# Layers of gated recurrence, attention, retention and feed-forward blocks on 512 tokens

A Trainium2 kernel in raw Bass, and a series of changes to it. Each change is traced through the code, then its result is given.

The kernel keeps 512 tokens of 1024 features in `acc` and carries them through the even layer, the odd attention layer, and further recurrence, retention and feed-forward blocks. SP loads weight pieces into three slots of `w_raw`; ScalarE and VectorE split each piece into a high and a low part, and the semaphores `loaded`, `rounded` and `split` of the slot pass it on until the PE uses it. Every engine has a `Progress` counter, `do` returns a token for each instruction, and `note` stores tokens under a name so that a later `wait` can order the reuse of a buffer or a PSUM bank. The even layer runs three trips of a hardware loop and one more body after it. In each of these rounds Pool also builds a part of the next layer's modulation from six pieces that pass through the three slots of `ada_raw`.

## The inputs

The reference program's inputs, by name, type and shape:

~~~text
x: float32 [1, 512, 1024]
c: float32 [1, 1024]
norm_g: float32 [2, 1024]
ada_w: float32 [2, 1024, 3072]
ada_b: float32 [2, 3072]
hgrn_lb: float32 [3, 512]
even_w_in: float32 [1, 1024, 3072]
hgrn_onorm_g: float32 [1, 512]
pool_w: float32 [1, 4, 128, 128]
pool_scale: float32 [1, 512]
even_w_out: float32 [1, 1024, 1024]
odd_w_in: float32 [1, 1024, 4112]
fox_b_f: float32 [1, 16]
fox_qnorm_g: float32 [1, 64]
fox_knorm_g: float32 [1, 64]
odd_w_out: float32 [1, 1024, 1024]
ffn_w_in_2: float32 [2, 2, 1024, 5632]
ffn_w_out_2: float32 [2, 2, 2816, 1024]
ln_g_2: float32 [2, 3, 1024]
ln_b_2: float32 [2, 3, 1024]
gla_w_in_2: float32 [1, 1024, 3088]
gla_w_gate_2: float32 [1, 16, 512]
gla_b_gate_2: float32 [1, 512]
gla_norm_g_2: float32 [1, 256]
gla_w_out_2: float32 [1, 1024, 1024]
ret_w_in_2: float32 [1, 1024, 6144]
ret_norm_g_2: float32 [1, 512]
ret_w_out_2: float32 [1, 2048, 1024]
ssd_w_in_2: float32 [0, 1024, 5152]
ssd_conv_w_2: float32 [0, 4, 3072]
ssd_conv_b_2: float32 [0, 3072]
ssd_dt_bias_2: float32 [0, 32]
ssd_a_log_2: float32 [0, 32]
ssd_d_2: float32 [0, 32]
ssd_norm_g_2: float32 [0, 2048]
ssd_w_out_2: float32 [0, 2048, 1024]
~~~

## The kernel

This version passes the check below. Parts that the changes do not touch are left out, as marked.

~~~python
from collections import defaultdict
from contextlib import ExitStack, contextmanager
import numpy as np
import concourse.bass as bass
from concourse import mybir
F32 = mybir.dt.float32
F32R = mybir.dt.float32r
I32 = mybir.dt.int32
ALU = mybir.AluOpType
ACT = mybir.ActivationFunctionType
AX = mybir.AxisListType.X
P = 128
T = 512
NT = T // P
D = 1024
KD = D // P
PIECE = 2048
SLOTS = 3
DFF = 2816
NH = 4
FOX_H = 16
DH = 64
EPS = 1e-6
LN_EPS = 1e-5
ALPHA = 4.0 ** 0.25
NEG = -1e30
CREDIT = 512
LEVELS = (1, 2, 4, 8, 16, 32, 64)
def _columns():
    at, out = 0, {}
    for name, n in (("ident", P), ("ones", P), ("block_ones", P), ("level", P * len(LEVELS)),
                    ("chunk_causal", P), ("causal_add", P), ("reset128", T), ("reset64", T),
                    ("pool_on", 16), ("pool_w", 4), ("pool_head", 64)):
        out[name] = (at, n)
        at += n
    return out, at
COLS, NCOLS = _columns()
def constant_tables():
    c = np.zeros((P, NCOLS), np.float32)
    def put(name, a):
        c[:, COLS[name][0]:COLS[name][0] + COLS[name][1]] = a
# ... lines 42 to 67 left out
    def __init__(self, prog, value, loop):
        self.prog, self.value, self.loop = prog, value, loop
class Progress:
    def __init__(self, k, name, eng, inc=1, credit=0):
        self.k, self.name, self.eng, self.inc = k, name, eng, inc
        self.sem = k.sem("s_" + name)
        self.n = credit
        self.seen = {}
        k.progs.append(self)
    def wait(self, *tokens):
        for t in tokens:
            if isinstance(t, str):
                self.k.wait_noted(self, t)
            elif isinstance(t, (list, tuple)):
                self.wait(*t)
            elif t is not None:
                self.k.wait_token(self, t)
class Kernel:
    def __init__(self, nc, ctx, counts):
        self.nc, self.ctx, self.counts = nc, ctx, counts
        self.loop, self.progs, self.noted, self.found = None, [], {}, {}
    def sem(self, name):
        return self.ctx.enter_context(self.nc.semaphore(name))
    def wait_token(self, me, t):
        L = self.loop
# ... lines 93 to 121 left out
    def prog(self, name):
        return next(p for p in self.progs if p.name == name)
    @contextmanager
    def rounds(self, name, n, pieces):
        L = Loop(self, name, n, pieces)
        with self.nc.Fori(0, n) as i:
            L.i = i
            self.loop = L
            yield i
            self.loop = None
        L.end()
        self.weights.end_loop(n, pieces)
class Loop:
    def __init__(self, k, name, n, pieces):
        self.k, self.name, self.n, self.pieces = k, name, n, pieces
        known = k.counts.get(name)
        self.dry = known is None
        self.pers = {} if self.dry else known["per"]
        self.last = {} if self.dry else known["last"]
        self.start = defaultdict(int, {p.name: p.n for p in k.progs})
    def per(self, prog):
        return self.pers.get(prog.name, 0)
# ... lines 144 to 153 left out
class Weights:
    def __init__(self, k, raw, hi, lo):
        self.k, self.raw, self.hi, self.lo = k, raw, hi, lo
        self.loaded = [k.sem(f"s_loaded{s}") for s in range(SLOTS)]
        self.rounded = [k.sem(f"s_rounded{s}") for s in range(SLOTS)]
        self.split = [k.sem(f"s_split{s}") for s in range(SLOTS)]
        for s in range(SLOTS):
            k.nc.vector.sem_inc(self.split[s], 1)
        self.n = {what: [0] * SLOTS for what in ("load", "convert", "use")}
    def number(self, what, s, k=1, plus=0):
        L, n = self.k.loop, self.n[what][s]
        if L is None:
            return n * k + plus
        return L.i * (L.pieces.count(s) * k) + (n * k + plus)
    def end_loop(self, n, pieces):
        for what in self.n:
            for s in range(SLOTS):
                self.n[what][s] += (n - 1) * pieces.count(s)
    def load(self, s, halves):
        self.n["load"][s] += 1
        sp = self.k.nc.sync
        sp.wait_ge(self.split[s], self.number("load", s))
        for dst, src in halves:
            sp.dma_start(dst, src).then_inc(self.loaded[s], 16)
    def convert(self, s, gate=None):
        self.n["convert"][s] += 1
        k, nc = self.k, self.k.nc
        if gate is None:
            nc.scalar.wait_ge(self.loaded[s], self.number("convert", s, k=32))
        else:
            nc.gpsimd.wait_ge(self.loaded[s], self.number("convert", s, k=32))
            po = k.prog("pool")
            po.wait("gate")
            raw = self.raw[:, s, :].rearrange("p (c n) -> p c n", n=D)
            ins = nc.gpsimd.tensor_tensor(raw, raw, gate.unsqueeze(1).broadcast_to((P, 2, D)), ALU.mult)
# ... lines 189 to 191 left out
        k.prog("act").wait(f"used{s}")
        nc.scalar.activation(self.hi[:, s, :], self.raw[:, s, :], ACT.Copy).then_inc(self.rounded[s], 1)
        nc.vector.wait_ge(self.rounded[s], self.number("convert", s))
        nc.vector.tensor_tensor(self.lo[:, s, :], self.raw[:, s, :], self.hi[:, s, :].bitcast(F32),
                                ALU.subtract).then_inc(self.split[s], 1)
    def use(self, s):
        self.n["use"][s] += 1
        self.k.nc.tensor.wait_ge(self.split[s], self.number("use", s, plus=1))
def build(nc, a, counts):
    with ExitStack() as ctx:
        k = Kernel(nc, ctx, counts)
        emit(nc, ctx, k, a)
        return k.found
def emit(nc, ctx, k, a):
    def sb(name, shape, dt=F32, c=ctx):
        return c.enter_context(nc.sbuf_tensor(name, shape, dt))
    psum = ctx.enter_context(nc.psum_tensor("psum", [P, 8, T], F32))
# ... lines 209 to 221 left out
    stat = sb("stat", [P, NT, 24])
    def const(name, lo=0, n=None):
        at, size = COLS[name]
        return consts[:, at + lo:at + lo + (size - lo if n is None else n)]
    ident, ones = const("ident"), const("ones")
    PE = Progress(k, "pe", nc.tensor, credit=CREDIT)
    SC = Progress(k, "act", nc.scalar, credit=CREDIT)
    VE = Progress(k, "dve", nc.vector, credit=CREDIT)
    PO = Progress(k, "pool", nc.gpsimd, credit=CREDIT)
    SP = Progress(k, "sp", nc.sync)
    for e in (PE, SC, VE, PO):
        e.eng.sem_inc(e.sem, CREDIT)
    W = k.weights = Weights(k, w_raw, w_hi, w_lo)
    def do(e, ins, note=None):
        ins.then_inc(e.sem, e.inc)
        e.n += e.inc
        t = Token(e, e.n, k.loop)
        if note:
            k.noted[note] = [t]
        return t
    def note(name, *tokens):
        k.noted[name] = [t for t in tokens if t is not None]
    queues = {}
    def dma(name, out, in_, eng=None):
        if name not in queues:
            queues[name] = Progress(k, "dma_" + name, eng or nc.gpsimd, inc=16)
        q = queues[name]
        return do(q, q.eng.dma_start(out, in_))
    def act(out, in_, func, *waits, **kw):
        SC.wait(*waits)
        return do(SC, nc.scalar.activation(out, in_, func, **kw))
    def tt(out, x, y, op, *waits, e=VE):
        e.wait(*waits)
        return do(e, e.eng.tensor_tensor(out, x, y, op))
    def ts(out, x, s1, s2, op0, op1, *waits, e=VE):
        e.wait(*waits)
        if s2 is None:
            return do(e, e.eng.tensor_scalar(out, x, s1, None, op0))
        return do(e, e.eng.tensor_scalar(out, x, s1, s2, op0, op1))
    def stt(out, x, s, y, op0, op1, *waits):
        VE.wait(*waits)
        return do(VE, nc.vector.scalar_tensor_tensor(out, x, s, y, op0, op1))
    def recip(out, x, *waits):
        VE.wait(*waits)
        return do(VE, nc.vector.reciprocal(out, x))
    def enter_scratch():
        for e in (SC, VE, PO):
            e.wait("scratch")
    def wait_apart(*tokens):
        VE.wait(*tokens, "spare")
        do(VE, nc.vector.memset(spare[:], 0.0), "spare")
    mult, add, sub = ALU.mult, ALU.add, ALU.subtract
    def three(out, ws, wl, xs, xl, first, last):
        nc.tensor.matmul(out, ws, xs, start=first, stop=False)
        nc.tensor.matmul(out, ws, xl, start=False, stop=False)
        return nc.tensor.matmul(out, wl, xs, start=False, stop=last)
    def project(s, c, b, last=True):
        PE.wait(f"bank{b}", "h7")
        for kk in range(KD):
            w = slice(kk * 256 + c * P, kk * 256 + (c + 1) * P)
            ins = three(bank[b][:], w_hi[:, s, w], w_lo[:, s, w], h_hi[:, kk, :], h_lo[:, kk, :],
                        kk == 0, kk == KD - 1)
        if last:
            return do(PE, ins, f"used{s}")
        return do(PE, ins)
# ... lines 287 to 299 left out
    def project_pair(s, b0, b1):
        for _ in project_steps(s, b0, b1):
            pass
        return k.noted["project"][0]
    def project_tokens(s, banks, c0=0, n=256, last=True):
        per = T // n
        done = []
        for t in range(NT):
            b = banks[t // per]
            if t % per == 0:
                PE.wait(f"bank{b}", "h7")
            o = bank[b][:, (t % per) * n:(t % per + 1) * n]
            for kk in range(KD):
# ... lines 313 to 321 left out
        return done
    def split_oh(c, value, *waits, hi=oh_hi, lo=oh_lo, free="oh"):
        t1 = act(hi[:, c, :], value, ACT.Copy, free, *waits)
        t2 = tt(lo[:, c, :], value, hi[:, c, :].bitcast(F32), sub, t1)
        return t2
    def out_step(s, ready, scale=1.0, order=(0, 1), hi=oh_hi, lo=oh_lo, free="oh", then=None):
        outs = [(t, n) for t in range(NT) for n in range(2)]
        def part(j, c, first, last):
            t, n = outs[j]
            b = 4 + j % 4
            x, w = slice(t * P, (t + 1) * P), slice(c * D + n * T, c * D + (n + 1) * T)
            nc.tensor.matmul(bank[b][:], hi[:, c, x], w_hi[:, s, w], start=first, stop=False)
            nc.tensor.matmul(bank[b][:], lo[:, c, x], w_hi[:, s, w], start=False, stop=False)
            return nc.tensor.matmul(bank[b][:], hi[:, c, x], w_lo[:, s, w], start=False, stop=last)
        def evacuate(j, done):
            t, n = outs[j]
            b = 4 + j % 4
            dst = acc[:, t, n * T:(n + 1) * T]
            e = stt(dst, bank[b][:], scale, dst, mult, add, done, "acc")
            note(f"bank{b}", e)
            return e
# ... lines 343 to 350 left out
        for j in range(8):
            if j >= 4:
                PE.wait(f"bank{4 + j % 4}")
                part(j, order[0], True, False)
            ins = part(j, order[1], False, True)
            if j == 7:
                done = do(PE, ins, f"used{s}")
# ... lines 358 to 361 left out
            if then and j % 2 == 1:
                then.tile(j // 2, last)
# ... lines 364 to 366 left out
    def wview(s, n=256):
        return w_raw[:, s, :].rearrange("p (k n) -> p k n", n=n)
    def load_columns(s, m, cols):
        v = m.rearrange("(k p) n -> p k n", p=P)
        W.load(s, [(wview(s)[:, :, c * P:(c + 1) * P], v[:, :, bass.ds(cols[c], P)]) for c in range(2)])
    def load_wide(s, m, col):
        v = m.rearrange("(k p) n -> p k n", p=P)
        W.load(s, [(wview(s)[:, c * 4:c * 4 + 4, :], v[:, c * 4:c * 4 + 4, bass.ds(col, 256)]) for c in range(2)])
    def load_rows(s, m, rows):
        W.load(s, [(w_raw[:, s, c * D:(c + 1) * D], m[bass.ds(rows[c], P), :]) for c in range(2)])
    def sigmoid_part(tmp, x, *waits):
        t = act(tmp, x, ACT.Exp, *waits, scale=-1.0)
        t = ts(tmp, tmp, 1.0, None, add, None, t)
        return recip(tmp, tmp, t)
    t_x = dma("x", acc[:], a["x"].rearrange("b (t p) d -> p (b t) d", p=P))
    k.noted["acc"] = [t_x]
    vrow = val[:, 0, 0:2 * P].rearrange("p (g n) -> p g n", n=P)
    ve_t = do(VE, nc.vector.memset(vrow, 0.0))
    do(PO, nc.gpsimd.memset(eps[:, 0:1], EPS))
    do(PO, nc.gpsimd.memset(eps[:, 1:2], LN_EPS))
# ... lines 387 to 393 left out
    for name, src, n in (
# ... lines 395 to 401 left out
            ("gla_g", a["gla_norm_g_2"].rearrange("l (j p) -> (l j) p", p=P), 2)):
        t_v = dma("vec", vrow[at:at + n, 0, :], src, nc.sync)
        vec[name] = at
        at += n
    for name, src in (("qnorm", a["fox_qnorm_g"]), ("knorm", a["fox_knorm_g"])):
        for half in range(2):
            t_v = dma("vec", vrow[at:at + 1, 0, half * DH:(half + 1) * DH], src, nc.sync)
        vec[name] = at
        at += 1
    assert at <= P
    t_v = dma("vec", vrow[0:48, 1, :], a["ln_g_2"].rearrange("l m (j p) -> (l m j) p", p=P), nc.sync)
    t_v = dma("vec", vrow[48:96, 1, :], a["ln_b_2"].rearrange("l m (j p) -> (l m j) p", p=P), nc.sync)
    fb = sb("fox_b", [FOX_H, 1])
    t_fb = dma("vec", fb[:], a["fox_b_f"].rearrange("a h -> h a"), nc.sync)
    narrow_raw = sb("narrow_raw", [P, 2, KD, 16])
    for n, m in enumerate((a["odd_w_in"][0][:, 4096:4112], a["gla_w_in_2"][0][:, 3072:3088])):
        t_narrow = dma("narrow", narrow_raw[:, n, :, :], m.rearrange("(k p) n -> p k n", p=P), nc.sync)
    t_consts = dma("consts", consts[:], a["consts"], nc.scalar)
    for e in (SC, VE, PE):
        e.wait(t_fb, t_consts)
    for g in range(2):
        t_tr = do(PE, nc.tensor.transpose(bank[0][:, g * P:(g + 1) * P], vrow[:, g, :], ident))
    SC.wait(t_tr)
    t_vc = act(vcol[:].rearrange("p g n -> p (g n)"), bank[0][:, 0:2 * P], ACT.Copy)
    note("bank0", t_vc)
    def vc(name, j, n=1, g=0):
        return vcol[:, g, bass.ds(vec[name] + j, n)]
    lbt = sb("lbt", [P, 12])
    lb, oml = sb("lb", [P, 4]), sb("oml", [P, 4])
# ... lines 431 to 433 left out
    for r in range(3):
        t = tt(lbt[:, 4 * r:4 * r + 4], x[r], lb[:], sub, t)
    t = act(lbt[:], lbt[:], ACT.Exp, t)
    t = tt(lb[:], lbt[:, 0:4], lbt[:, 4:8], add, t)
# ... lines 438 to 441 left out
    cond = sb("cond", [P, 8])
    sg = sb("sg", [P, 8])
    t = sigmoid_part(sg[:], vc("c", 0, 8))
    t_cond = tt(cond[:], vc("c", 0, 8), sg[:], mult, t)
    mod = sb("mod", [P, 2, 24])
    first = ctx.enter_context(ExitStack())
    gate = sb("gate", [P, D], c=first)
    AR = 3
    ada_buf = ctx.enter_context(ExitStack())
    ada_loaded = [k.sem(f"s_ada_loaded{r}") for r in range(AR)]
    ada_sum = val[:, 2:4, :].rearrange("p a (j n) -> p (a j) n", n=P)
    def ada_load(i, j):
        r = j % AR
        SP.wait(f"ada{r}")
        nc.sync.dma_start(ada_raw[:, r, :].rearrange("p (k n) -> p k n", n=P),
                          a["ada_w"][1].rearrange("(k p) n -> p k n", p=P)[:, :, bass.ds(i * 768 + j * P, P)]
                          ).then_inc(ada_loaded[r], 16)
    def ada_piece(i, j):
        r = j % AR
        nc.gpsimd.wait_ge(ada_loaded[r], i * 32 + 16 * (j // AR + 1))
        w = ada_raw[:, r, :]
        t = tt(w.rearrange("p (k n) -> p k n", n=P), w.rearrange("p (k n) -> p k n", n=P),
               cond[:].unsqueeze(2).broadcast_to((P, KD, P)), mult, "ada_sum", e=PO)
        t = tt(w[:, 0:512], w[:, 0:512], w[:, 512:1024], add, t, e=PO)
        t = tt(w[:, 0:256], w[:, 0:256], w[:, 256:512], add, t, e=PO)
        t = tt(ada_sum[:, j, :], w[:, 0:P], w[:, P:2 * P], add, t, e=PO)
        note(f"ada{r}", t)
        if j + AR < 6:
            ada_load(i, j + AR)
        return t
    def ada_columns(i, b, ready):
        PE.wait(ready, f"bank{b}")
        for j in range(6):
            ins = nc.tensor.matmul(bank[b][:, j:j + 1], ada_sum[:, j, :], ones[:, 0:1], start=True, stop=True)
        t = do(PE, ins, "ada_sum")
        t = tt(mod[:, 1, bass.ds(i * 6, 6)], bank[b][:, 0:6], vc("ada_b", 24 + i * 6, 6), add, t)
        note(f"bank{b}", t)
        note("mod", t)
    even_w, odd_w = a["even_w_in"][0], a["odd_w_in"][0]
    diag4 = val[:, 3, :].rearrange("p (t n) -> p t n", n=P)
    class Boundary:
        def __init__(self, gain, shift, by_diag=False):
            self.gain, self.shift, self.by_diag = gain, shift, by_diag
            self.ready = [None] * NT
        def tile(self, t, ready):
            self.ready[t] = ready
        def features(self):
            lo4, hi4 = range(4), range(4, KD)
            order = ((0, lo4), (1, lo4), (0, hi4), (1, hi4), (2, lo4), (2, hi4), (3, lo4), (3, hi4))
            for t, chunks in order:
                PE.wait(self.ready[t])
                rhs = diag4[:, t, :] if self.by_diag else ident
                for j in chunks:
                    if t == 0:
                        PE.wait(f"bank{j}")
                    o, x = bank[j][:, t * P:(t + 1) * P], acc[:, t, j * P:(j + 1) * P]
                    if self.by_diag:
                        ins = nc.tensor.matmul(o, x, rhs, start=True, stop=True)
                    else:
                        ins = nc.tensor.transpose(o, x, rhs)
                done = do(PE, ins)
                if t == 3 and chunks is lo4:
                    done4 = done
            note("transposed", done)
            if self.by_diag:
                note("val3", done)
            g, b = self.gain, self.shift
            def parts(j):
                d = done4 if j < 4 else done
                x, v = bank[j][:], val[:, j % 4, :]
                if j % 2 == 0:
                    hi = act(h_hi[:, j, :], x, ACT.Identity, d, scale=g[:, j:j + 1], bias=b[:, j:j + 1])
                    f = act(v, x, ACT.Identity, f"val{j % 4}", scale=g[:, j:j + 1], bias=b[:, j:j + 1])
                else:
                    f = ts(v, x, g[:, j:j + 1], b[:, j:j + 1], mult, add, d, f"val{j % 4}")
                    hi = act(h_hi[:, j, :], v, ACT.Copy, f)
                note(f"bank{j}", f)
                return hi, f
            made = [parts(0)]
            for j in range(KD):
                if j + 1 < KD:
                    made.append(parts(j + 1))
                hi, f = made[j]
                t = tt(h_lo[:, j, :], val[:, j % 4, :], h_hi[:, j, :].bitcast(F32), sub, hi, f)
                note(f"val{j % 4}", t)
                note(f"h{j}", t)
            self.rest()
        def rest(self):
            pass
    class Modulated(Boundary):
        def __init__(self, l):
            t = ts(col8[:, 0, :], mod[:, l, 8:16], 1.0, None, add, None, "mod", "col8")
            self.cols = tt(col8[:, 0, :], col8[:, 0, :], vc("norm_g", l * 8, 8), mult, t)
            SC.wait(self.cols)
            super().__init__(col8[:, 0, :], mod[:, l, 0:8], by_diag=True)
        def tile(self, t, ready):
            x = stat[:, t, 0:1]
            r = act(val[:, 0:2, :], acc[:, t, :].rearrange("p (a b) -> p a b", a=2), ACT.Square, ready,
                    "val0", "val1", accum_out=x)
            note("val0", r)
            note("val1", r)
            r = act(x, x, ACT.Ln, r, scale=1.0 / D, bias=eps[:, 0:1])
            r = act(x, x, ACT.Exp, r, scale=-0.5)
            self.ready[t] = ts(diag4[:, t, :], ident, x, None, mult, None, r, "transposed")
    def spread_gate(l):
        v = val[:, 0:2, :].rearrange("p a (j n) -> p (a j) n", n=P)
        t = tt(v, ident.unsqueeze(1).broadcast_to((P, KD, P)),
               mod[:, l, 16:24].unsqueeze(2).broadcast_to((P, KD, P)), mult, "mod", "val0", "val1", "val2", "val3")
        for c in range(2):
            PE.wait(t, f"bank{c}")
            tp = do(PE, nc.tensor.matmul(bank[c][:], ones, val[:, c, :], start=True, stop=True))
            note(f"val{c}", tp)
            t_g = act(gate[:, c * T:(c + 1) * T], bank[c][:], ACT.Copy, tp, "gate")
            note(f"bank{c}", t_g)
        note("gate", t_g)
    with ExitStack() as c2:
        NP = 3 * D // 256
        RING = 5
        first_w, first_sum = sb("ada_first", [P, RING, KD * 256], c=c2), sb("first_sum", [P, RING, 256], c=c2)
        w0 = a["ada_w"][0].rearrange("(k p) n -> p k n", p=P)
        def fetch(n):
            SP.wait(f"ada_free{n % RING}")
            note(f"arrived{n}", dma(f"ada_first{n % RING}", first_w[:, n % RING, :].rearrange("p (k n) -> p k n", n=256),
                                    w0[:, :, n * 256:(n + 1) * 256], nc.sync))
        for n in range(RING):
            fetch(n)
        def first_columns(n0, n1, b):
            for n in range(n0, n1):
                x, w = first_sum[:, n % RING, :], first_w[:, n % RING, :]
                VE.wait(f"arrived{n}", f"first_sum{n % RING}")
                t = ts(x, w[:, 0:256], cond[:, 0:1], None, mult, None, t_cond)
                for kk in range(1, KD):
                    t = stt(x, w[:, kk * 256:(kk + 1) * 256], cond[:, kk:kk + 1], x, mult, add, t)
                note(f"ada_free{n % RING}", t)
                if n + RING < NP:
                    fetch(n + RING)
                PE.wait(t, f"bank{b}")
                for c in range(2):
                    ins = nc.tensor.matmul(bank[b][:, 2 * n + c:2 * n + c + 1], x[:, c * P:(c + 1) * P],
                                           ones[:, 0:1], start=True, stop=True)
                t = do(PE, ins, f"first_sum{n % RING}")
            cols = slice(2 * n0, 2 * n1)
            t = tt(mod[:, 0, cols], bank[b][:, cols], vc("ada_b", 2 * n0, 2 * (n1 - n0)), add, t)
            note(f"bank{b}", t)
            note("mod", t)
            return t
        for e in (SC, VE, PE):
            e.wait(t_x)
        first_columns(0, 2 * NP // 3, 7)
        start = Modulated(0)
        for t in range(NT):
            start.tile(t, None)
        start.features()
        first_columns(2 * NP // 3, NP, 0)
        spread_gate(0)
    note("scratch", *k.noted["h7"], *k.noted["gate"])
    ada_raw = sb("ada_raw", [P, AR, 1024], c=ada_buf)
    PO.wait(t_cond)
    def cross_tiles(q0, kend, edge, ex, ST, vw, b0, b1, *waits):
        t1 = ts(ex[:, 0, :], q0[:, 2 * P:3 * P], edge[:, 1:2], None, mult, None, *waits)
        t2 = ts(ex[:, 1, :], q0[:, 3 * P:4 * P], edge[:, 2:3], None, mult, None)
        t3 = ts(ex[:, 2, :], ex[:, 1, :], edge[:, 1:2], None, mult, None, t2)
        PE.wait(t3, f"bank{b0}", f"bank{b1}")
        for n, (b, o, j, rhs) in enumerate(((b0, 0, 0, q0[:, P:2 * P]), (b0, 1, 0, ex[:, 0, :]), (b0, 2, 0, ex[:, 2, :]),
                             (b1, 0, 1, q0[:, 2 * P:3 * P]), (b1, 1, 1, ex[:, 1, :]),
                             (b1, 2, 2, q0[:, 3 * P:4 * P]))):
            t = do(PE, nc.tensor.matmul(bank[b][:, o * P:(o + 1) * P], kend[:, j * P:(j + 1) * P],
                                        rhs, start=True, stop=True))
        note("cross", t)
        u1 = act(ST[:, P:T], bank[b0][:, 0:3 * P], ACT.Copy, t, "pv")
        u2 = act(ST[:, 640 + P:640 + 3 * P], bank[b1][:, 0:2 * P], ACT.Copy)
        u3 = act(ST[:, 1280 + P:1280 + 2 * P], bank[b1][:, 2 * P:3 * P], ACT.Copy)
        note(f"bank{b0}", u1)
        note(f"bank{b1}", u3)
        return u3
    def diag_scores(kk, qq, b, *waits):
        PE.wait(f"bank{b}", *waits)
        for j in range(NT):
            t = nc.tensor.matmul(bank[b][:, j * P:(j + 1) * P], kk[:, j * P:(j + 1) * P],
                                 qq[:, j * P:(j + 1) * P], start=True, stop=True)
        return do(PE, t)
    def keep_diag(ST, mask, b, t):
        diag = ST.rearrange("p (j x) -> p j x", x=640)[:, :, 0:P]
        m = mask.bitcast(I32).unsqueeze(1).broadcast_to((P, NT, P))
        wait_apart(t, "diag")
        u = do(VE, nc.vector.copy_predicated(diag, m, bank[b][:].rearrange("p (j x) -> p j x", x=P)))
        note(f"bank{b}", u)
        note("diag", u)
        return u
    def masked_diag(ST, mask, kk, qq, b, *waits):
        t = diag_scores(kk, qq, b, *waits)
        return t, keep_diag(ST, mask, b, t)
    def head_values(b, v, c, ST, *waits):
        PE.wait(f"bank{b}", *waits)
        for j in range(NT):
            ins = nc.tensor.matmul(bank[b][:, j * P:T], v[:, j, c * P:(c + 1) * P],
                                   ST[:, j * 640:j * 640 + T - j * P], start=j == 0, stop=j == NT - 1)
        return do(PE, ins)
    def tile_view(x, n=P):
        return x.rearrange("p (j n) -> p j n", n=n)
    with ExitStack() as c2:
        enter_scratch()
        s_q, s_key, s_cum = (sb(n, [P, T], c=c2) for n in ("e_q", "e_key", "e_cum"))
        s_v = sb("e_v", [P, NT, P], c=c2)
        s_ga, s_ex = val[:, 1, :], val[:, 0, 0:3 * P].rearrange("p (a n) -> p a n", n=P)
        s_u = sb("e_u", [P, 2, 16 + T], c=c2)
        s_d, s_E = sb("e_d", [P, 2, T], c=c2), sb("e_E", [P, 2, T], c=c2)
        s_qs, s_ks = sb("e_qs", [P, 2, T], c=c2), sb("e_ks", [P, 2, T], c=c2)
        s_q0, s_kend = sb("e_q0", [P, T], c=c2), sb("e_kend", [P, T], c=c2)
        s_gb = s_ks[:, 0, :]
        s_f = s_kend
        s_edge = sb("e_edge", [P, NT], c=c2)
        ST = sb("e_ST", [P, NT * 640], c=c2)
        s_sq, s_rs = s_qs[:, 1, :], s_ks[:, 1, :]
        s_pw = val[:, 0, 3 * P:T]
        do(PO, nc.gpsimd.memset(ST[:], 0.0))
        do(PO, nc.gpsimd.memset(s_qs[:], 0.0))
        do(PO, nc.gpsimd.memset(s_ks[:], 0.0))
        t_z = do(PO, nc.gpsimd.memset(s_u[:], 0.0))
        SC.wait(t_z); VE.wait(t_z)
        def even_body(i, then=None):
            load_columns(0, even_w, (i * P, i * P + 512))
            load_columns(1, even_w, (i * P + 1024, i * P + 1536))
            load_columns(2, even_w, (i * P + 2048, i * P + 2560))
            PO.wait("e_pw")
            t_pw = dma("pool_w", s_pw, a["pool_w"][0][bass.ds(i, 1)].rearrange("g c d -> (g c) d"))
            load_rows(1, a["even_w_out"][0], (i * P, i * P + 512))
            for j in range(AR):
                ada_load(i, j)
            ada_piece(i, 0)
            ada_piece(i, 1)
            W.convert(1)
            W.use(0)
            tq = tf = project_pair(0, 0, 1)
            t = sigmoid_part(s_f[:], bank[1][:], tf, "cross")
            note("bank1", t)
            t = ts(s_f[:], s_f[:], oml[:, bass.ds(i, 1)], lb[:, bass.ds(i, 1)], mult, add, t)
            t_key = ts(s_key[:], s_f[:], -1.0, 1.0, mult, add, t, "e_key")
            t_q = act(s_q[:], bank[0][:], ACT.Copy, tq, "e_q")
            note("bank0", t_q)
            t = act(s_f[:], s_f[:], ACT.Ln, t_key)
            VE.wait(t)
            t_cum = do(VE, nc.vector.tensor_tensor_scan(s_cum[:], const("reset128"), s_f[:], 0.0, mult, add))
            W.convert(2)
            W.use(1)
            (tv,) = project_tokens(1, [2], 0, P, last=False)
            tga = project(1, 1, 3)
            t_v = act(s_v[:].rearrange("p t n -> p (t n)"), bank[2][:], ACT.Copy, tv, "e_v")
            note("bank2", t_v)
            W.convert(1, gate[:])
            cum4 = tile_view(s_cum[:])
            t_E = act(s_E[:, 0, :], s_cum[:], ACT.Exp, t_cum, "e_E0")
            t_q0 = tt(s_q0[:], s_q[:], s_E[:, 0, :], mult, t_E, t_q, "cross")
            t_ed = act(s_edge[:], cum4[:, :, P - 1], ACT.Exp)
            t = tt(tile_view(s_d[:, 0, :]), cum4[:, :, P - 1:P].broadcast_to((P, NT, P)), cum4, sub, "e_d0")
            t = act(s_d[:, 0, :], s_d[:, 0, :], ACT.Exp, t)
            t_kend = tt(s_kend[:], s_key[:], s_d[:, 0, :], mult, t)
# ... lines 699 to 701 left out
            def level_operands(n):
                h, z = LEVELS[n], n % 2
                nb = T // (2 * h)
                q3, k3, c3, d3, E3, qs3, ks3 = (x.rearrange("p (b n) -> p b n", n=2 * h) for x in (
                    s_q[:], s_key[:], s_cum[:], s_d[:, z, :], s_E[:, z, :], s_qs[:, z, :], s_ks[:, z, :]))
                lo_, hi_ = slice(0, h), slice(h, 2 * h)
                t = tt(d3, c3, c3[:, :, h - 1:h].broadcast_to((P, nb, 2 * h)), sub, f"e_d{z}", t_cum, e=PO)
                t1 = act(E3[:, :, hi_], d3[:, :, hi_], ACT.Exp, t, f"e_E{z}")
                t2 = act(E3[:, :, lo_], d3[:, :, lo_], ACT.Exp, scale=-1.0)
                note(f"e_d{z}", t2)
                tt(qs3[:, :, hi_], q3[:, :, hi_], E3[:, :, hi_], mult, t1, t_q, f"e_qs{z}")
                t = tt(ks3[:, :, lo_], k3[:, :, lo_], E3[:, :, lo_], mult, t2)
                note(f"e_E{z}", t)
                return t
# ... lines 716 to 720 left out
            for n in range(len(LEVELS)):
# ... lines 722 to 725 left out
                u = keep_diag(ST[:], ident if n == 0 else const("level", (n - 1) * P, P), 6 + z, td)
                td = diag_scores(s_ks[:, z, :], s_qs[:, z, :], 7 - z, ready)
                note(f"e_qs{z}", td)
                ready = after
                next(steps)
            u = keep_diag(ST[:], const("level", (len(LEVELS) - 1) * P, P), 6 + len(LEVELS) % 2, td)
            tu = tgb = k.noted["project"][0]
            note("e_key", td)
            note("e_q", td)
            t_ga = act(s_ga, bank[3][:], ACT.Silu, tga, "e_ga")
            note("bank3", t_ga)
            t_gb = act(s_gb, bank[1][:], ACT.Silu, tgb, "e_qs0")
            note("bank1", t_gb)
            t = act(s_u[:, 0, 16:16 + T], bank[0][:], ACT.Copy, tu, "e_u")
            t_u = act(s_E[:, 0, :], bank[0][:], ACT.Copy, "e_E0")
            note("bank0", t_u)
            nc.scalar.preload_act_table_set("natural_log_exp_and_others")
            VE.wait(t_u)
            for n in range(4):
                sh = 2 ** n
                src, dst = s_u[:, n % 2, :], s_u[:, (n + 1) % 2, :]
                t = stt(dst[:, 16:16 + T], src[:, 16 - sh:16 - sh + T],
                        const("pool_on")[:, bass.ds(i * 4 + n, 1)], src[:, 16:16 + T], mult, add, t)
            pooled = s_u[:, 0, 16:16 + T]
            t = tt(s_u[:, 0, 16:32], s_u[:, 0, 16:32], const("pool_head")[:, bass.ds(i * 16, 16)], mult, t)
            t = stt(s_qs[:, 0, :], pooled, const("pool_w")[:, bass.ds(i, 1)], s_E[:, 0, :], mult, sub, t)
            note("e_E0", t)
            note("e_u", t)
            PE.wait(t, "bank0", t_pw, t_pw)
            t = do(PE, nc.tensor.matmul(bank[0][:], s_pw, s_qs[:, 0, :], start=True, stop=True))
            note("e_pw", t)
            t = stt(s_gb, bank[0][:], vc("pool_scale", i), s_gb, mult, mult, t, t_gb)
            note("bank0", t)
            r1 = split_oh(1, s_gb, t)
            note("e_qs0", r1)
            tp = head_values(2, s_v[:], 0, ST[:], u, t_v, t_cr)
            note("pv", tp)
            note("e_v", tp)
            t = act(s_sq, bank[2][:], ACT.Square, tp, "e_qs1")
            PE.wait(t, "bank3")
            t = do(PE, nc.tensor.matmul(bank[3][:], ones, s_sq, start=True, stop=True))
            t = act(s_rs, bank[3][:], ACT.Ln, t, scale=1.0 / P, bias=eps[:, 0:1])
            note("bank3", t)
            t = act(s_rs, s_rs, ACT.Exp, t, scale=-0.5)
            t = stt(s_rs, bank[2][:], vc("onorm", i), s_rs, mult, mult, t)
            note("bank2", t)
            t = tt(s_ga, s_ga, s_rs, mult, t, t_ga)
            note("e_qs1", t)
            r0 = split_oh(0, s_ga, t)
            note("e_ga", r0)
            ada_columns(i, 7, t_ada)
            W.convert(0)
            W.use(1)
            out_step(1, (r1, r0), order=(1, 0), then=then and then())
        W.convert(0)
        with k.rounds("even", NH - 1, [0, 1, 2, 1]) as i:
            even_body(i)
        even_body(NH - 1, then=lambda: Modulated(1))
        spread_gate(1)
    note("scratch", *k.noted["h7"], *k.noted["gate"])
    ada_buf.close()
    def narrow(n, b, ctx2, name):
        hi, lo = sb(name + "_hi", [P, KD, P], F32R, ctx2), sb(name + "_lo", [P, KD, P], F32R, ctx2)
        t1 = do(VE, nc.vector.memset(hi[:].bitcast(F32), 0.0))
        t2 = do(VE, nc.vector.memset(lo[:].bitcast(F32), 0.0))
        t3 = act(hi[:, :, 0:16], narrow_raw[:, n, :, :], ACT.Copy, t_narrow, t1, t2)
        t4 = tt(lo[:, :, 0:16], narrow_raw[:, n, :, :], hi[:, :, 0:16].bitcast(F32), sub, t2, t3)
        PE.wait(t4, "h7", f"bank{b}")
        for kk in range(KD):
            ins = three(bank[b][:], hi[:, kk, :], lo[:, kk, :], h_hi[:, kk, :], h_lo[:, kk, :],
                        kk == 0, kk == KD - 1)
        return do(PE, ins)
    def log_sigmoid(out, tmp, xb, *waits):
        t = act(tmp, xb, ACT.Abs, *waits)
        t = act(tmp, tmp, ACT.Exp, t, scale=-1.0)
        t = act(tmp, tmp, ACT.Ln, t, bias=eps[0:tmp.shape[0], 2:3])
        return stt(out, xb, 0.0, tmp, ALU.min, sub, t)
    with ExitStack() as c2:
        enter_scratch()
        cum = sb("o_cum", [FOX_H, T], c=c2)
        with ExitStack() as c3:
            t = narrow(0, 0, c3, "fl")
            xb, tmp, lf = (sb(n, [FOX_H, T], c=c3) for n in ("fl_x", "fl_t", "fl_l"))
            t = act(xb[:], bank[0][0:FOX_H, :], ACT.Identity, t, bias=fb[:, 0:1])
            note("bank0", t)
            t = log_sigmoid(lf[:], tmp[:], xb[:], t)
            VE.wait(t)
            t1 = do(VE, nc.vector.memset(tmp[:], 1.0))
            VE.wait(t1, t)
            t_cum = do(VE, nc.vector.tensor_tensor_scan(cum[:], tmp[:], lf[:], 0.0, mult, add))
            note("scratch", t_cum)
        enter_scratch()
        gq8 = sb("o_gq8", [P, 1], c=c2)
        t_gq = ts(gq8[:], vc("qnorm", 0), DH ** -0.5, None, mult, None)
# ... lines 820 to 825 left out
        def head_norm(dst, g, src, b, *waits):
            tb = []
            for c in range(2):
                t = act(o_sq[:, c, :], bank[src + c][:], ACT.Square, waits[c], "o_S0")
                PE.wait(t, f"bank{b + c}")
                tb.append(do(PE, nc.tensor.matmul(bank[b + c][:], const("block_ones"), o_sq[:, c, :],
                                                  start=True, stop=True)))
            note("o_S0", *tb)
            for c in range(2):
# ... lines 835 to 841 left out
        def odd_body(i, then=None):
# ... lines 843 to 851 left out
            for hh in range(4):
                z = hh % 2
                t = ts(o_row[:, z, :], cum[:], ident[0:FOX_H, bass.ds(i * 4 + hh, 1)], -1.0, mult, mult, f"o_row{z}")
                PE.wait(t, f"bank{4 + z}")
                t = do(PE, nc.tensor.matmul(bank[4 + z][:], ones[0:FOX_H, :], o_row[:, z, :], start=True, stop=True),
                       f"o_row{z}")
                t_bias = act(o_bias[:, hh, :], bank[4 + z][:], ACT.Copy, t, "o_bias")
                note(f"bank{4 + z}", t_bias)
            t_qn = head_norm(o_qn, gq8[:, 0:1], 0, 4, tq, tq)
# ... lines 861 to 864 left out
            for c in range(2):
                t_v = act(o_v[:, 2 * c:2 * c + 2, :].rearrange("p t n -> p (t n)"), bank[6 + c][:], ACT.Copy,
                          tv[c], "o_v")
                note(f"bank{6 + c}", t_v)
            W.convert(1, gate[:])
            W.use(0)
            tg = project_tokens(0, (0, 1))
# ... lines 872 to 876 left out
            def scores(n):
# ... lines 878 to 880 left out
                for e in range(2):
                    rows = slice(e * DH, (e + 1) * DH)
                    x = nc.tensor.matmul(bank[b + e][:, 0:w], o_qn[rows, pair, t * P:w],
                                         o_kn[rows, pair, 0:w], start=True, stop=True)
                x = do(PE, x)
                S = o_S[:, z, :, 0:w]
# ... lines 887 to 892 left out
                m = o_m[:, 2 * n:2 * n + 2]
                y = do(VE, nc.vector.tensor_reduce(m, S, AX, ALU.max))
                y = ts(m, m, -1.0, None, mult, None, y)
                for e in range(2):
# ... lines 897 to 956 left out
            def rest(self):
                PO.wait("transposed")
                note("acc", do(PO, nc.gpsimd.tensor_tensor(
                    acc[:], acc[:], alpha[:, 0:1].unsqueeze(2).broadcast_to((P, NT, D)), mult)))
# ... lines 961 to 967 left out
        def __init__(self, l, m, final=False):
            at = (l * 3 + m) * KD
            self.final, self.out = final, []
            PO.wait("ln_vec")
            dma("ln_vec", lng[:], a["ln_g_2"][l, m].partition_broadcast(P))
            self.vec = dma("ln_vec", lnb[:], a["ln_b_2"][l, m].partition_broadcast(P))
            super().__init__(vcol[:, 1, at:at + 8], vcol[:, 1, 48 + at:56 + at])
        def begin(self):
            if not self.final:
                act(lng[:], lng[:], ACT.Copy, self.vec, scale=ALPHA)
                self.vec = act(lnb[:], lnb[:], ACT.Copy, scale=ALPHA)
            return self
# ... lines 980 to 997 left out
        def features(self):
            if self.final:
                SP.wait(self.out[-1])
            else:
                super().features()
        def rest(self):
            for t in range(NT):
                g = tt(acc[:, t, :], acc[:, t, :], lng[:], mult, "transposed", self.vec, e=PO)
                g = tt(acc[:, t, :], acc[:, t, :], lnb[:], add, g, e=PO)
            note("acc", g)
            note("ln_vec", g)
    def ffn(l, w):
        with ExitStack() as c2:
            enter_scratch()
            f_s, f_h = sb(f"f_s{l}{w}", [P, 2, T], c=c2), sb(f"f_h{l}{w}", [P, 2, T], c=c2)
            ffn_rounds(f_s, f_h, l, w)
            note("scratch", *k.noted["h7"])
    def ffn_rounds(f_s, f_h, l, w):
        w_in, w_out = a["ffn_w_in_2"][l, w], a["ffn_w_out_2"][l, w]
        def hidden(s):
            tg = tu = project_pair(s, 2 * s, 2 * s + 1)
            t = act(f_s[:, s, :], bank[2 * s][:], ACT.Silu, tg, f"f_h{s}")
            note(f"bank{2 * s}", t)
            t = tt(f_h[:, s, :], f_s[:, s, :], bank[2 * s + 1][:], mult, t, tu)
            note(f"bank{2 * s + 1}", t)
            r = split_oh(s, f_h[:, s, :], t)
            note(f"f_h{s}", r)
            return r
        def body(i, more=True, then=None):
            load_columns(0, w_in, (i * 256, i * 256 + DFF))
            load_columns(1, w_in, (i * 256 + P, i * 256 + P + DFF))
# ... lines 1029 to 1046 left out
    def gla():
        m = a["gla_w_in_2"][0]
        with ExitStack() as c2:
# ... lines 1050 to 1065 left out
            ST = sb("g_ST", [P, NT * 640], c=c2)
# ... lines 1067 to 1070 left out
            def body(i, then=None):
# ... lines 1072 to 1130 left out
                tsq = []
                PE.wait(t_v, *k.noted["bank5"], *k.noted["bank4"])
                for c in range(2):
                    tp = head_values(6 + c, g_v[:], c, ST[:], u)
# ... lines 1135 to 1161 left out
    def retention():
        m = a["ret_w_in_2"][0]
        with ExitStack() as c2:
# ... lines 1165 to 1170 left out
            t3 = dma("ret_g", ng, a["ret_norm_g_2"][0].partition_broadcast(P))
            VE.wait(t1, t2, t3)
            qr, kr = sb("r_q", [P, 2, T], c=c2), sb("r_k", [P, 2, T], c=c2)
            r_t = val
            r_v, r_g = sb("r_v", [P, NT, T], c=c2), sb("r_g", [P, NT, T], c=c2)
            ST = sb("r_ST", [P, NT, T], c=c2)
# ... lines 1177 to 1279 left out
_INS = ["x", "c", "norm_g", "ada_w", "ada_b", "hgrn_lb", "even_w_in", "hgrn_onorm_g", "pool_w", "pool_scale",
# ... lines 1281 to 1283 left out
def kernel(**inputs):
# ... lines 1285 to 1291 left out
    for _ in range(2):
        nc = _bacc.Bacc("TRN2", target_bir_lowering=False, num_devices=1)
        dt = _mybir.dt.float32
        a = {n: nc.dram_tensor(f"in_{n}", v.shape, dt, kind="ExternalInput").ap() for n, v in arrays.items()}
        a["out"] = nc.dram_tensor("out", (1, T, D), dt, kind="ExternalOutput").ap()
# ... lines 1297 to 1300 left out
~~~

## The check

Each version is built for the chip and then run in the instruction-level simulator with its race detector on. The run must end, and the outputs must be finite and agree with the reference within bounds. A version can fail by a data race (a PSUM bank conflict among them), a semaphore race, a deadlock, NaN or inf, wrong values, a read of memory that it has not written, or a refusal by the build. The simulator fills memory that was never written with NaN and refuses most reads of bytes that still belong to an earlier tile.

## Change 1, to the kernel above

~~~diff
--- before.py
+++ after.py
@@ -466,8 +466,6 @@
         t = tt(w[:, 0:256], w[:, 0:256], w[:, 256:512], add, t, e=PO)
         t = tt(ada_sum[:, j, :], w[:, 0:P], w[:, P:2 * P], add, t, e=PO)
         note(f"ada{r}", t)
-        if j + AR < 6:
-            ada_load(i, j + AR)
         return t
     def ada_columns(i, b, ready):
         PE.wait(ready, f"bank{b}")
@@ -666,7 +664,7 @@
             PO.wait("e_pw")
             t_pw = dma("pool_w", s_pw, a["pool_w"][0][bass.ds(i, 1)].rearrange("g c d -> (g c) d"))
             load_rows(1, a["even_w_out"][0], (i * P, i * P + 512))
-            for j in range(AR):
+            for j in range(6):
                 ada_load(i, j)
             ada_piece(i, 0)
             ada_piece(i, 1)
@@ -787,9 +785,9 @@
     def narrow(n, b, ctx2, name):
         hi, lo = sb(name + "_hi", [P, KD, P], F32R, ctx2), sb(name + "_lo", [P, KD, P], F32R, ctx2)
         t1 = do(VE, nc.vector.memset(hi[:].bitcast(F32), 0.0))
-        t2 = do(VE, nc.vector.memset(lo[:].bitcast(F32), 0.0))
-        t3 = act(hi[:, :, 0:16], narrow_raw[:, n, :, :], ACT.Copy, t_narrow, t1, t2)
-        t4 = tt(lo[:, :, 0:16], narrow_raw[:, n, :, :], hi[:, :, 0:16].bitcast(F32), sub, t2, t3)
+        do(VE, nc.vector.memset(lo[:].bitcast(F32), 0.0))
+        t3 = act(hi[:, :, 0:16], narrow_raw[:, n, :, :], ACT.Copy, t_narrow, t1)
+        t4 = tt(lo[:, :, 0:16], narrow_raw[:, n, :, :], hi[:, :, 0:16].bitcast(F32), sub, t3)
         PE.wait(t4, "h7", f"bank{b}")
         for kk in range(KD):
             ins = three(bank[b][:], hi[:, kk, :], lo[:, kk, :], h_hi[:, kk, :], h_lo[:, kk, :],
~~~

The change issues all six `ada_load` calls ahead of the pieces, instead of three there and three from inside `ada_piece`, and removes `narrow`'s explicit waits on the `lo` memset. Two things are to be checked: whether each load of j = 3 to 5 waits for the same round's `ada_piece` to finish reading its `ada_raw` slot, and whether the `lo` memset completes before `t4` writes `lo[:, :, 0:16]`.

`ada_load` writes slot `r = j % AR` with `AR = 3`, so j = 0 and j = 3 both fill `ada_raw[:, 0, :]`. Its only guard is `SP.wait(f"ada{r}")`, and the matching `note(f"ada{r}", t)` is made inside `ada_piece`. The loop over `range(6)` stands before `ada_piece(i, 0)`, so the wait for j = 3 can name only a piece of an earlier round, and round 0 has none. SP does not wait on `ada_loaded[0]` between the two loads either. The Trainium skill ("DMA: Bandwidth & Descriptors") states that two DMAs on one queue are not ordered in their writes and that only the completion semaphore orders them. In round 0 two DMAs therefore write slot 0 unordered, a data race on `ada_raw`.

In `narrow`, `t4` waits for `t3`, and `t3` waits for `t1`, the memset of `hi`. The memset of `lo` is the following DVE instruction, and no wait before `t4` covers it, so both write `lo[:, :, 0:16]` without a wait. This second fault lies after the even rounds; the loads of round 0 come first.

Verdict: it fails with a data race.

Result: the version failed with a data race.

~~~text
RaceCondition: Single-core race (core 0)
WRITE(ada_raw) without proper synchronization with prior op WRITE(ada_raw) that updates s_ada_loaded0 to 16, but this WRITE only waited on s_ada_loaded0 >= 0. Both are SDMA packets (numbered per (queue, engine) ring, over the whole run, in the order their producers registered them): prior is packets on HWDGE queue of SP (qSPDynamicHW) engines 0,1,2,3,4,5,6,7,8,9,10,11,12,13,14,15 (#37 on engine 0); current is packets on HWDGE queue of SP (qSPDynamicHW) engines 0,1,2,3,4,5,6,7,8,9,10,11,12,13,14,15 (#40 on engine 0): same ring (engine 0), but no packet from #37 up to (not including) #40 carries [cut]
[cut]
~~~

## Change 2, to the kernel above

~~~diff
--- before.py
+++ after.py
@@ -466,8 +466,6 @@
         t = tt(w[:, 0:256], w[:, 0:256], w[:, 256:512], add, t, e=PO)
         t = tt(ada_sum[:, j, :], w[:, 0:P], w[:, P:2 * P], add, t, e=PO)
         note(f"ada{r}", t)
-        if j + AR < 6:
-            ada_load(i, j + AR)
         return t
     def ada_columns(i, b, ready):
         PE.wait(ready, f"bank{b}")
@@ -594,7 +592,7 @@
         start.features()
         first_columns(2 * NP // 3, NP, 0)
         spread_gate(0)
-    note("scratch", *k.noted["h7"], *k.noted["gate"])
+    note("scratch", *k.noted["mod"])
     ada_raw = sb("ada_raw", [P, AR, 1024], c=ada_buf)
     PO.wait(t_cond)
     def cross_tiles(q0, kend, edge, ex, ST, vw, b0, b1, *waits):
@@ -664,9 +662,9 @@
             load_columns(1, even_w, (i * P + 1024, i * P + 1536))
             load_columns(2, even_w, (i * P + 2048, i * P + 2560))
             PO.wait("e_pw")
-            t_pw = dma("pool_w", s_pw, a["pool_w"][0][bass.ds(i, 1)].rearrange("g c d -> (g c) d"))
+            t_pw = dma("pool_w", s_pw[:], a["pool_w"][0][bass.ds(i, 1)].rearrange("g c d -> (g c) d"))
             load_rows(1, a["even_w_out"][0], (i * P, i * P + 512))
-            for j in range(AR):
+            for j in range(6):
                 ada_load(i, j)
             ada_piece(i, 0)
             ada_piece(i, 1)
~~~

The change issues all six `ada_load` calls before the pieces, notes `scratch` from `mod` instead of `h7` and `gate`, and writes `s_pw[:]` in the DMA. Two things are to be checked: whether each load of j = 3 to 5 waits for the same round's reader of its `ada_raw` slot, and whether `mod`'s token follows every access to the scratch that `enter_scratch` hands on.

Loads j = 0 and j = 3 share slot 0, and the note `ada0` of this round is first made by `ada_piece(i, 0)`, after the loop. In round 0 nothing orders the second load behind the first or behind its reader. SP reaches these loads only after `load_rows` passes `split[1]` >= 2, which needs round 0's `W.convert(1)` on ScalarE and VectorE, both held by `t_z` before.

The last `mod` note comes from `first_columns(2 * NP // 3, NP, 0)`. Its token follows the readers of `first_w` and `first_sum`. `spread_gate(0)` comes later: the next DVE instruction writes `val[:, 0:2, :]`, 1024 columns, and the PE then reads them.

`PO.wait("scratch")` now stops at the `mod` token. Pool runs four memsets, none on `val`; `PO.wait("e_pw")` has nothing to await in round 0; the DMA then writes `s_pw`, which is `val[:, 0, 384:512]`. No line puts it behind the DVE write or the PE read, so `val` races. Pool issues it next after the memset of `t_z`, so this fault is met before the loads.

Verdict: it fails with a data race.

Result: the version failed with a data race.

~~~text
RaceCondition: Single-core race (core 0)
WRITE(val) without proper synchronization with prior op WRITE(val) which is DVE instruction #131, but this WRITE is only synchronized with DVE instructions through #130. The current op is SDMA packets on SWDGE queue 0 (qPoolDynamic) engines 0,1,2,3,4,5,6,7,8,9,10,11,12,13,14,15 (#1 on engine 0).
Prior Instruction I-502 : DVE TensorTensor wait:S[s_dve]>=642 out=[dt.float32@val_set:[[2048, 128], [1, 1024]]] in=[dt.float32@consts_set:[[2644, 128], [0, 8], [1, 128]], dt.float32@mod_set+16:[[48, 128], [1, 8], [0, 128]]] op=AluOpType.mult  update:S[s_dve]++1
[cut]
~~~

## Change 3, to the kernel above

~~~diff
--- before.py
+++ after.py
@@ -787,9 +787,9 @@
     def narrow(n, b, ctx2, name):
         hi, lo = sb(name + "_hi", [P, KD, P], F32R, ctx2), sb(name + "_lo", [P, KD, P], F32R, ctx2)
         t1 = do(VE, nc.vector.memset(hi[:].bitcast(F32), 0.0))
-        t2 = do(VE, nc.vector.memset(lo[:].bitcast(F32), 0.0))
-        t3 = act(hi[:, :, 0:16], narrow_raw[:, n, :, :], ACT.Copy, t_narrow, t1, t2)
-        t4 = tt(lo[:, :, 0:16], narrow_raw[:, n, :, :], hi[:, :, 0:16].bitcast(F32), sub, t2, t3)
+        do(VE, nc.vector.memset(lo[:].bitcast(F32), 0.0))
+        t3 = act(hi[:, :, 0:16], narrow_raw[:, n, :, :], ACT.Copy, t_narrow, t1)
+        t4 = tt(lo[:, :, 0:16], narrow_raw[:, n, :, :], hi[:, :, 0:16].bitcast(F32), sub, t3)
         PE.wait(t4, "h7", f"bank{b}")
         for kk in range(KD):
             ins = three(bank[b][:], hi[:, kk, :], lo[:, kk, :], h_hi[:, kk, :], h_lo[:, kk, :],
~~~

The change drops the token of the `lo` memset in `narrow`, so that `t3` waits for `t_narrow` and `t1`, and `t4` for `t3` alone. Two things are to be checked: whether the `lo` memset is ordered before `t4`'s write of `lo[:, :, 0:16]`, and whether `PE.wait(t4, ...)` also covers the memset's zeros in the other columns of `lo`.

`t1` is the token of the `hi` memset, and the `lo` memset is the next DVE instruction, one count later. `t3` runs on ScalarE and waits for `t_narrow` and `t1`, so it may finish while the `lo` memset is still writing. `t4` waits for `t3` alone, and that chain reaches back to the `hi` memset and no further. The memset writes 8 x 128 elements per partition, and `t4` writes 8 x 16 of the same elements.

Both writers sit on the DVE queue, which fixes only their issue order. The Trainium skill ("VectorE: DVE Perf Modes") calls the flush after a Vector instruction a start-to-start gap and not a data-visibility fence. With no wait on the memset's count, the two writes of `lo[:, :, 0:16]` are unsynchronised, a data race.

`PE.wait(t4, ...)` awaits a DVE count that includes the memset's own increment, and in the odd layer the next DVE instruction depends on these matmuls. Columns 16 to 127 are therefore zero before the PE reads them. That place holds; the race stands before it.

Verdict: it fails with a data race.

Result: the version failed with a data race.

~~~text
RaceCondition: Single-core race (core 0)
WRITE(fl_lo) without proper synchronization with prior op WRITE(fl_lo) which is DVE instruction #413, but this WRITE is only synchronized with DVE instructions through #412.
Prior Instruction I-2455 : DVE Memset out=[dt.float32@fl_lo_set:[[1024, 128], [1, 1024]]] mode=Const constant=0  update:S[s_dve]++1
Current Instruction I-2460 : DVE TensorTensor wait:S[s_act]>=700 out=[dt.float32r@fl_lo_set:[[1024, 128], [128, 8], [1, 16]]] in=[dt.float32@narrow_raw_set:[[256, 128], [1, 128]], dt.float32@fl_hi_set:[[1024, 128], [128, 8], [1, 16]]] op=AluOpType.subtract  update:S[s_dve]++1
~~~

## Change 4, to the kernel above

~~~diff
--- before.py
+++ after.py
@@ -466,8 +466,6 @@
         t = tt(w[:, 0:256], w[:, 0:256], w[:, 256:512], add, t, e=PO)
         t = tt(ada_sum[:, j, :], w[:, 0:P], w[:, P:2 * P], add, t, e=PO)
         note(f"ada{r}", t)
-        if j + AR < 6:
-            ada_load(i, j + AR)
         return t
     def ada_columns(i, b, ready):
         PE.wait(ready, f"bank{b}")
~~~

The change removes from `ada_piece` the call that issues `ada_load(i, j + AR)` after a piece, and leaves the loop over `range(AR)` in `even_body` as it is. Two things are to be checked: whether `ada_loaded[r]` reaches the value that `ada_piece` awaits for j = 3 to 5, and whether `ada_raw` holds the columns of piece j when that piece multiplies them.

With the call gone, a round issues `ada_load` for j = 0, 1 and 2 only, so `ada_loaded[r]` gains 16 per round. `ada_piece` awaits `i * 32 + 16 * (j // AR + 1)`: in round 0 that is 16 for j = 0 to 2 and 32 for j = 3 to 5. Pool stops at j = 3 with `ada_loaded[0]` at 16.

The next increment is round 1's load of j = 0, which SP issues after `load_rows` into slot 1. That waits for `split[1]` >= 4. The initial increment and round 0's two converts give 3. The fourth is round 1's first `W.convert(1)`, whose subtraction follows round 0's write of `mod[:, 1, ...]` on VectorE, a strict FIFO queue by the Trainium skill ("PSUM — Partial Sum Buffer"). That write waits for the PE in `ada_columns`, which waits for `t_ada` to read all six sums. Pool waits for SP, SP for VectorE, VectorE for the PE, and the PE for Pool.

`ada_raw[:, 0, :]` still holds piece 0's partial sums, and no DMA brings piece 3's columns. That fault lies behind the wait and is never reached.

Verdict: it deadlocks.

Result: the version deadlocked.

~~~text
DeadlockException: Deadlock detected!
simulate(): machine quiescent with 34 timeline(s) still parked — deadlock:
  core 0 I-11294: parked on SemWait { wait: SyncWait { sync_type: semaphore, id: 112, ant_name: Some("s_split1"), wait_mode: sem_ge_reg, wait_value: None, wait_reg: Some("SP_tmp_592") }, receive_overhead_ns: 0 }
  core 0 I-1193: parked on SemWait { wait: SyncWait { sync_type: semaphore, id: 118, ant_name: Some("s_ada_loaded0"), wait_mode: sem_ge_reg, wait_value: None, wait_reg: Some("Pool_tmp_1190") }, receive_overhead_ns: 35 }
  core 0 I-1195: parked on DeviceAcquire { device: Engine { engine: Pool, component: WAIT_STAGE }, role: OTHER, parts: DeviceParts { mask: 65535, mode: 0 } }
[cut]
~~~

## Change 5, to the kernel above

~~~diff
--- before.py
+++ after.py
@@ -466,8 +466,6 @@
         t = tt(w[:, 0:256], w[:, 0:256], w[:, 256:512], add, t, e=PO)
         t = tt(ada_sum[:, j, :], w[:, 0:P], w[:, P:2 * P], add, t, e=PO)
         note(f"ada{r}", t)
-        if j + AR < 6:
-            ada_load(i, j + AR)
         return t
     def ada_columns(i, b, ready):
         PE.wait(ready, f"bank{b}")
@@ -787,9 +785,9 @@
     def narrow(n, b, ctx2, name):
         hi, lo = sb(name + "_hi", [P, KD, P], F32R, ctx2), sb(name + "_lo", [P, KD, P], F32R, ctx2)
         t1 = do(VE, nc.vector.memset(hi[:].bitcast(F32), 0.0))
-        t2 = do(VE, nc.vector.memset(lo[:].bitcast(F32), 0.0))
-        t3 = act(hi[:, :, 0:16], narrow_raw[:, n, :, :], ACT.Copy, t_narrow, t1, t2)
-        t4 = tt(lo[:, :, 0:16], narrow_raw[:, n, :, :], hi[:, :, 0:16].bitcast(F32), sub, t2, t3)
+        do(VE, nc.vector.memset(lo[:].bitcast(F32), 0.0))
+        t3 = act(hi[:, :, 0:16], narrow_raw[:, n, :, :], ACT.Copy, t_narrow, t1)
+        t4 = tt(lo[:, :, 0:16], narrow_raw[:, n, :, :], hi[:, :, 0:16].bitcast(F32), sub, t3)
         PE.wait(t4, "h7", f"bank{b}")
         for kk in range(KD):
             ins = three(bank[b][:], hi[:, kk, :], lo[:, kk, :], h_hi[:, kk, :], h_lo[:, kk, :],
~~~

The change removes the `ada_load(i, j + AR)` call from `ada_piece`, leaving the loop over `range(AR)`, and drops `narrow`'s explicit waits on the `lo` memset. Two things are to be checked: whether the DMAs issued per round raise `ada_loaded[r]` to the value that `ada_piece` awaits for every j, and whether the `lo` memset completes before `t4` writes `lo[:, :, 0:16]`.

Each `ada_piece` pair j and j + 3 shares one slot and one semaphore: in round 0 they await `ada_loaded[r]` at 16 and 32. The only loads left are those of `range(AR)`, one DMA of 16 per slot and round. Pieces 0 to 2 pass, and Pool parks at piece 3, which needs 32 where `ada_loaded[0]` holds 16.

Only the j = 0 load of round 1 could add to it. Before that load, SP's second load of slot 1 awaits `split[1]` >= 1 * 2 + 2 = 4, while the initial increment and round 0's two converts end at 3. The fourth increment is a VectorE subtraction of round 1, queued behind round 0's `tt` into `mod`. That `tt` needs the PE matmuls of `ada_columns`, which await `t_ada` to read six sums, and Pool has not written the fourth. No engine in this circle can move: a deadlock.

In `narrow`, `t4` follows `t3`, which follows `t_narrow` and `t1` only, so no wait orders the `lo` memset before `t4` writes `lo[:, :, 0:16]`. That is a second fault, a race, but `narrow` comes after the even rounds and VectorE is held in round 0.

Verdict: it deadlocks.

Result: the version deadlocked.

~~~text
DeadlockException: Deadlock detected!
simulate(): machine quiescent with 34 timeline(s) still parked — deadlock:
  core 0 I-11290: parked on SemWait { wait: SyncWait { sync_type: semaphore, id: 112, ant_name: Some("s_split1"), wait_mode: sem_ge_reg, wait_value: None, wait_reg: Some("SP_tmp_592") }, receive_overhead_ns: 0 }
  core 0 I-1193: parked on SemWait { wait: SyncWait { sync_type: semaphore, id: 118, ant_name: Some("s_ada_loaded0"), wait_mode: sem_ge_reg, wait_value: None, wait_reg: Some("Pool_tmp_1190") }, receive_overhead_ns: 35 }
  core 0 I-1195: parked on DeviceAcquire { device: Engine { engine: Pool, component: WAIT_STAGE }, role: OTHER, parts: DeviceParts { mask: 65535, mode: 0 } }
[cut]
~~~
